# Regrouped small-parameter loads, attention normalisation moved from GpSimd to ScalarE, and a new schedule for the modulation multiply-accumulates

A Trainium2 kernel in raw Bass, reviewed for correctness before it was run.

## The reference

~~~python
import jax, jax.numpy as jnp
from jax import lax
import numpy as np
D_MODEL = 1024
BATCH = 1
SEQ = 512
DEPTH = 2
N_EVEN = (DEPTH + 1) // 2
N_ODD = DEPTH // 2
EPS = 1e-6
N_MOD = 6
ATTN_WIDTH = D_MODEL // 2
HEAD_DIM = 64
N_HEADS = ATTN_WIDTH // HEAD_DIM
Q_PER_KV = 4
N_KV_HEADS = N_HEADS // Q_PER_KV
KV_WIDTH = N_KV_HEADS * HEAD_DIM
WINDOW = 128
BLOCK = 128
CONV_WIDTH = D_MODEL - ATTN_WIDTH
CONV_K = 3
IN_WIDTH = ATTN_WIDTH + 2 * KV_WIDTH + 3 * CONV_WIDTH
SPLITS = (ATTN_WIDTH,
          ATTN_WIDTH + KV_WIDTH,
          ATTN_WIDTH + 2 * KV_WIDTH,
          ATTN_WIDTH + 2 * KV_WIDTH + CONV_WIDTH,
          ATTN_WIDTH + 2 * KV_WIDTH + 2 * CONV_WIDTH)
MIX_OUT_WIDTH = ATTN_WIDTH + CONV_WIDTH
POOL_SIZES = (2, 4, 8, 16)
N_POOL_GROUPS = len(POOL_SIZES)
POOL_GROUP = D_MODEL // N_POOL_GROUPS
N_EXPERTS = 16
N_EXPERT_GROUPS = 4
EXPERTS_PER_GROUP = N_EXPERTS // N_EXPERT_GROUPS
TOP_K = 2
EXPERT_FF = 256
kernel_name = "hybrid_swa_conv_pool_grouped_moe_adaln"
def rms_norm(x, g):
    xf = x.astype(jnp.float32)
    y = xf * lax.rsqrt(jnp.mean(xf * xf, axis=-1, keepdims=True) + EPS)
    return (y * g.astype(jnp.float32)).astype(x.dtype)
def alibi_slopes(n):
    return 2.0 ** (-8.0 * (jnp.arange(n, dtype=jnp.float32) + 1.0) / n)
def sliding_window_attention(q, k, v, sinks):
    b, s, _ = q.shape
    nb = s // BLOCK
    qb = q.reshape(b, nb, BLOCK, N_KV_HEADS, Q_PER_KV, HEAD_DIM).astype(jnp.float32)
    kb = k.reshape(b, nb, BLOCK, N_KV_HEADS, HEAD_DIM).astype(jnp.float32)
    vb = v.reshape(b, nb, BLOCK, N_KV_HEADS, HEAD_DIM).astype(jnp.float32)
    def with_prev(t):
        prev = jnp.pad(t, ((0, 0), (1, 0), (0, 0), (0, 0), (0, 0)))[:, :nb]
        return jnp.concatenate([prev, t], axis=2)
    kk, vv = with_prev(kb), with_prev(vb)
    scores = jnp.einsum('bnqkgd,bnskd->bnkgqs', qb, kk) * (HEAD_DIM ** -0.5)
    dist = (jnp.arange(BLOCK)[:, None] + BLOCK) - jnp.arange(2 * BLOCK)[None, :]
    in_window = (dist >= 0) & (dist < WINDOW)
    has_prev = (jnp.arange(nb)[:, None, None] > 0) | (jnp.arange(2 * BLOCK) >= BLOCK)[None, None, :]
    mask = in_window[None] & has_prev
    slopes = alibi_slopes(N_HEADS).reshape(N_KV_HEADS, Q_PER_KV)
    scores = scores - slopes[:, :, None, None] * dist.astype(jnp.float32)
    scores = jnp.where(mask[None, :, None, None], scores, -jnp.inf)
    sink = sinks.astype(jnp.float32).reshape(N_KV_HEADS, Q_PER_KV)[None, None, :, :, None]
    m = jnp.maximum(scores.max(axis=-1), sink)
    p = jnp.exp(scores - m[..., None])
    denom = p.sum(axis=-1) + jnp.exp(sink - m)
    out = jnp.einsum('bnkgqs,bnskd->bnqkgd', p, vv)
    out = out / jnp.transpose(denom, (0, 1, 4, 2, 3))[..., None]
    return out.reshape(b, s, ATTN_WIDTH).astype(q.dtype)
def short_conv_mixer(b_gate, c_gate, xv, w):
    u = c_gate * xv
    y = lax.conv_general_dilated(u, w[:, None, :].astype(u.dtype), window_strides=(1,),
                                 padding=[(CONV_K - 1, 0)],
                                 dimension_numbers=('NWC', 'WIO', 'NWC'),
                                 feature_group_count=CONV_WIDTH)
    return b_gate * y
def multiscale_pool_mixer(h, w_pool, scale):
    b, s, d = h.shape
    hf = h.astype(jnp.float32)
    csum = jnp.cumsum(hf, axis=1)
    pos = jnp.arange(1, s + 1, dtype=jnp.float32)
    outs = []
    for g, w in enumerate(POOL_SIZES):
        sl = slice(g * POOL_GROUP, (g + 1) * POOL_GROUP)
        cg = csum[..., sl]
        lag = jnp.pad(cg, ((0, 0), (w, 0), (0, 0)))[:, :s]
        mean = (cg - lag) / jnp.minimum(pos, float(w))[None, :, None]
        outs.append(mean - hf[..., sl])
    pooled = jnp.stack(outs, axis=2)
    mixed = jnp.einsum('bsgc,gce->bsge', pooled, w_pool.astype(jnp.float32)).reshape(b, s, d)
    return (mixed * scale.astype(jnp.float32)).astype(h.dtype)
def grouped_moe(h, w_router, b_router, w_gate, w_up, w_down):
    b, s, d = h.shape
    t = h.reshape(b * s, d)
    scores = jax.nn.sigmoid(jnp.dot(t.astype(jnp.float32), w_router.astype(jnp.float32)))
    biased = (scores + b_router.astype(jnp.float32)).reshape(-1, N_EXPERT_GROUPS, EXPERTS_PER_GROUP)
    group_score = lax.top_k(biased, TOP_K)[0].sum(axis=-1)
    best_group = jnp.argmax(group_score, axis=-1)
    in_group = best_group[:, None] == jnp.arange(N_EXPERT_GROUPS)[None, :]
    masked = jnp.where(in_group[:, :, None], biased, -jnp.inf).reshape(-1, N_EXPERTS)
    _, idx = lax.top_k(masked, TOP_K)
    wts = jnp.take_along_axis(scores, idx, axis=-1)
    wts = wts / wts.sum(axis=-1, keepdims=True)
    gates = jnp.sum(jax.nn.one_hot(idx, N_EXPERTS, dtype=jnp.float32) * wts[..., None], axis=1)
    out = jnp.zeros((b * s, d), jnp.float32)
    for e in range(N_EXPERTS):
        hid = jax.nn.silu(t @ w_gate[e]) * (t @ w_up[e])
        out = out + gates[:, e:e + 1] * (hid @ w_down[e]).astype(jnp.float32)
    return out.reshape(b, s, d).astype(h.dtype)
def setup_inputs(seed: int = 0) -> dict:
    key = jax.random.key(seed)
    ks = jax.random.split(key, 20)
    f32 = jnp.float32
    nrm = lambda k, shape, sc: jax.random.normal(k, shape, f32) * sc
    return {
        "x": nrm(ks[0], (BATCH, SEQ, D_MODEL), 1.0),
        "c": nrm(ks[1], (BATCH, D_MODEL), 1.0),
        "w_ada": nrm(ks[2], (DEPTH, D_MODEL, N_MOD * D_MODEL), 0.5 * D_MODEL ** -0.5),
        "b_ada": nrm(ks[3], (DEPTH, N_MOD * D_MODEL), 0.02),
        "norm_mix": 1.0 + nrm(ks[4], (DEPTH, D_MODEL), 0.05),
        "norm_ffn": 1.0 + nrm(ks[5], (DEPTH, D_MODEL), 0.05),
        "w_in": nrm(ks[6], (N_EVEN, D_MODEL, IN_WIDTH), D_MODEL ** -0.5),
        "w_out": nrm(ks[7], (N_EVEN, MIX_OUT_WIDTH, D_MODEL), MIX_OUT_WIDTH ** -0.5),
        "sinks": nrm(ks[8], (N_EVEN, N_HEADS), 0.5),
        "conv_w": nrm(ks[9], (N_EVEN, CONV_K, CONV_WIDTH), CONV_K ** -0.5),
        "w_pool": nrm(ks[10], (N_ODD, N_POOL_GROUPS, POOL_GROUP, POOL_GROUP), POOL_GROUP ** -0.5),
        "pool_scale": 1.0 + nrm(ks[11], (N_ODD, D_MODEL), 0.1),
        "w_router": nrm(ks[12], (D_MODEL, N_EXPERTS), D_MODEL ** -0.5),
        "b_router": nrm(ks[13], (N_EXPERTS,), 0.01),
        "w_gate": nrm(ks[14], (DEPTH, N_EXPERTS, D_MODEL, EXPERT_FF), D_MODEL ** -0.5),
        "w_up": nrm(ks[15], (DEPTH, N_EXPERTS, D_MODEL, EXPERT_FF), D_MODEL ** -0.5),
        "w_down": nrm(ks[16], (DEPTH, N_EXPERTS, EXPERT_FF, D_MODEL), EXPERT_FF ** -0.5),
        "norm_final": 1.0 + nrm(ks[17], (D_MODEL,), 0.05),
    }
def reference(x, c, w_ada, b_ada, norm_mix, norm_ffn, w_in, w_out, sinks, conv_w,
              w_pool, pool_scale, w_router, b_router, w_gate, w_up, w_down, norm_final):
    cond = jax.nn.silu(c)
    h = x
    for layer in range(DEPTH):
        mod = cond @ w_ada[layer] + b_ada[layer]
        sh1, sc1, g1, sh2, sc2, g2 = [m[:, None, :] for m in jnp.split(mod, N_MOD, axis=-1)]
        u = rms_norm(h, norm_mix[layer]) * (1 + sc1) + sh1
        j = layer // 2
        if layer % 2 == 0:
            proj = u @ w_in[j]
            q, k, v, bg, cg, xv = jnp.split(proj, SPLITS, axis=-1)
            attn = sliding_window_attention(q, k, v, sinks[j])
            conv = short_conv_mixer(bg, cg, xv, conv_w[j])
            mix = jnp.concatenate([attn, conv], axis=-1) @ w_out[j]
        else:
            mix = multiscale_pool_mixer(u, w_pool[j], pool_scale[j])
        h = h + g1 * mix
        u = rms_norm(h, norm_ffn[layer]) * (1 + sc2) + sh2
        h = h + g2 * grouped_moe(u, w_router, b_router, w_gate[layer], w_up[layer], w_down[layer])
    return rms_norm(h, norm_final)
_drawn_inputs = setup_inputs
def setup_inputs(seed=0):
    import zlib
    import numpy as np
    out = dict(_drawn_inputs(seed))
    spreads = {}
    factors = {'sinks': 3.131}
    for name, (base, spread) in spreads.items():
        noise = np.random.default_rng([zlib.crc32(name.encode()), seed]).standard_normal(out[name].shape)
        drawn = base * np.exp(spread * noise) if base else spread * noise
        out[name] = __import__('jax').numpy.asarray(drawn.astype(out[name].dtype))
    for name, factor in factors.items():
        out[name] = (out[name] * factor).astype(out[name].dtype)
    return out
~~~

## The kernel before

This version passed the check below.

Parts that the change does not touch are left out, as marked.

~~~python
from contextlib import ExitStack
import concourse.bass as bass
from concourse import mybir
F32 = mybir.dt.float32
BF16 = mybir.dt.bfloat16
I32 = mybir.dt.int32
U32 = mybir.dt.uint32
ALU = mybir.AluOpType
ACT = mybir.ActivationFunctionType
AX = mybir.AxisListType
P = 128
SEQ, D = 512, 1024
T = SEQ // P
KD = D // P
LAYERS = 2
EPS = 1e-6
MODW = 6 * D
PIECES = [(l, a) for l in range(LAYERS) for a in range(6) if l or a > 1]
NPC = len(PIECES)
ABUF = 5
PAIRS = KD // 2
HD, HEADS, KVH = 64, 8, 2
GH = HEADS // KVH
AW = HEADS * HD
K0, V0, B0, C0, X0 = AW, AW + 128, AW + 256, AW + 256 + 512, AW + 256 + 1024
CC = 4
E, EG, EPG, FF = 16, 4, 4, 256
NSLOT = 4
FAR = 4096.0
HEAD_AT = [[kv * GH + 2 * (g % 2) + g // 2 for g in range(GH)] for kv in range(KVH)]
ATT_U = T * KVH
TABLE = [(0,), (1,), (2, 3)]
TABLES = len(TABLE)
TC = 5
HEAD = 1
ROUNDS = SEQ // P - 1
C_ID, C_BEF, C_DIST, C_SLOT, C_ONE, C_TOK, C_JLT, C_FST, C_PICK, C_END = (
    0, 128, 256, 512, 640, 768, 776, 792, 796, 797)
POOL_MAX = 16
M_IN, M_FIRST, M_WIDE, M_END = 0, P + POOL_MAX, P + POOL_MAX, 2 * (P + POOL_MAX)
def trunk(nc, x, c, w_ada, b_ada, norm_mix, norm_ffn, w_in, w_out, sinks, conv_w, w_pool, pool_scale,
          w_router, b_router, w_gate, w_up, w_down, norm_final, consts, pool_mats, out, mod_dram, xhat_dram, h_dram):
    ctx = ExitStack()
    with ctx:
        ctx.enter_context(nc.allow_non_contiguous_dma(reason="vectors of 1024 channels, 128k + p at partition p"))
        def sb(name, shape, dt=F32):
            return ctx.enter_context(nc.sbuf_tensor(name, shape, dt))
        def sem(name):
            return ctx.enter_context(nc.semaphore(name))
# ... lines 50 to 54 left out
        SLOT = 3 * KD * FF
        ring = sb("ring", [P, 3 * SLOT])
        WQKV, WC = KD * B0, KD * 512
# ... lines 58 to 61 left out
        WO_EARLY = WQKV // D
# ... lines 63 to 79 left out
        WORK = 42 * 256
# ... lines 81 to 95 left out
        PAIR = KD * 512
# ... lines 97 to 145 left out
        psA = ctx.enter_context(nc.psum_tensor("psA", [P, 1024], F32))
        ps2 = ctx.enter_context(nc.psum_tensor("ps2", [P, 512], F32))
        ps3 = ctx.enter_context(nc.psum_tensor("ps3", [P, 512], F32))
        ps4 = ctx.enter_context(nc.psum_tensor("ps4", [P, 512], F32))
        ps5 = ctx.enter_context(nc.psum_tensor("ps5", [P, 512], F32))
        psY = ctx.enter_context(nc.psum_tensor("psY", [P, 1024], F32))
# ... lines 152 to 154 left out
        gu_ps = [ps3, ps4]
        tile_ps = [ps3, ps4]
        first_ps = [psY[:, 0:512], psY[:, 512:1024], psA[:, 0:512], psA[:, 512:1024], ps2[:, :], ps3[:, :]]
        const_in = sem("const_in")
        x_in = [sem(f"x_in{t}") for t in range(T)]
        c_in, small_in = sem("c_in"), sem("small_in")
        eps_ready, brow_clear = sem("eps_ready"), sem("brow_clear")
        ada_in = [sem(f"ada_in{b}") for b in range(ABUF)]
        bias_in = sem("bias_in")
        vrow_in, vcol_banked, condb_ready = sem("vrow_in"), sem("vcol_banked"), sem("condb_ready")
        first_in = [sem(f"first_in{q}{half}") for q in range(PAIRS - 1) for half in "ab"]
        first_read, first_row, first_col = sem("first_read"), sem("first_row"), sem("first_col")
        win_in = {part: sem(f"win_in_{part}") for part in (0, 1, 2, 3, "c", "x", "b")}
        wout_in = sem("wout_in")
        wpool_in = sem("wpool_in")
# ... lines 170 to 193 left out
        negmax_ready, exp_done = sem("negmax_ready"), sem("exp_done")
        rden_ready, prob_ready = sem("rden_ready"), sem("prob_ready")
        probT_banked, probT_ready = sem("probT_banked"), sem("probT_ready")
        att_banked, att_ready = sem("att_banked"), sem("att_ready")
# ... lines 198 to 217 left out
        ov_link = [sem(f"ov_link{l}") for l in range(LAYERS)]
        ov_tab = [sem(f"ov_tab{l}") for l in range(LAYERS)]
        ov_idx = [sem(f"ov_idx{l}") for l in range(LAYERS)]
        ov_xg = [sem(f"ov_xg{l}") for l in range(LAYERS)]
        ov_xb = [sem(f"ov_xb{l}") for l in range(LAYERS)]
        ov_xT = [sem(f"ov_xT{l}") for l in range(LAYERS)]
        ov_gu = [sem(f"ov_gu{l}") for l in range(LAYERS)]
        ov_sil = [sem(f"ov_sil{l}") for l in range(LAYERS)]
        ov_hid = [sem(f"ov_hid{l}") for l in range(LAYERS)]
        ov_hb = [sem(f"ov_hb{l}") for l in range(LAYERS)]
        ov_hT = [sem(f"ov_hT{l}") for l in range(LAYERS)]
        ov_dn = [sem(f"ov_dn{l}") for l in range(LAYERS)]
        ov_y = [sem(f"ov_y{l}") for l in range(LAYERS)]
        ov_out = [sem(f"ov_out{l}") for l in range(LAYERS)]
        ov_through = [sem(f"ov_through{l}") for l in range(LAYERS)]
        N_SMALL = 10
        PROJ = [("q", i) for i in range(4)] + [("k", 0), ("v", 0)] + [(n, i) for i in range(CC) for n in "cxb"]
        ACT_SIDE = {"q", "k", "v", "c"}
        act_before = [sum(n in ACT_SIDE for n, _ in PROJ[:m]) for m in range(len(PROJ) + 1)]
        BESIDE = [([7], [8]), ([9], [10]), ([11], [12]), ([13], [14]), ([15], [16]), ([17], [])] + [([], [])] * 3
        LAG = 2
        PLACES = [8, 12] + [3] * 18 + [2, 2, 2] + [0] * 6
        assert sum(PLACES) == NPC * KD
        def place_macs(i):
            at = sum(PLACES[:i])
            return range(at, at + PLACES[i])
        def place_totals(i):
            def summed(i):
                if i < 2:
                    return max(i, 0)
                return NPC if i == len(PLACES) - 1 else sum(PLACES[:i - LAG + 1]) // KD
            return range(summed(i - 1), summed(i))
        def unit_places(u, q, what):
            return what(2 + 3 * u + q)
        LOADS = {0: ("c", C0), KD: ("x", X0), KD + 4: ("b", B0)}
        WO_AT = [5 * KD, 8 * KD]
        def mod_waits(eng, n):
# ... lines 255 to 288 left out
        def _(sp):
# ... lines 290 to 324 left out
            for q in range(PAIRS):
                if q == 3:
                    sp.wait_ge(first_read, 1)
                src = w_ada[0].rearrange("(p j) (a n) -> p j a n", j=KD, n=D)[:, :, 0:2, q * 2 * P:(q + 1) * 2 * P]
                for half in range(2):
                    for a in range(2):
                        sp.dma_start(first_w[q][:, 4 * half:4 * half + 4, a], src[:, 4 * half:4 * half + 4, a]
                                     ).then_inc(first_in[2 * (q % 3) + half], 16)
                sp.dma_start(win_qkv[:, 2 * q:2 * q + 2, :], wsrc[:, 2 * q:2 * q + 2, 0:B0]).then_inc(win_in[q], 16)
# ... lines 334 to 350 left out
            sp.dma_start(pmat, pool_mats).then_inc(wpool_in, 16)
            sp.dma_start(psc, pool_scale.partition_broadcast(P).rearrange("p a d -> p (a d)")).then_inc(wpool_in, 16)
            for l in range(LAYERS):
                for t in range(T):
# ... lines 355 to 384 left out
        def _(pool):
            def load_cols(s):
                l, half = s // 2, s % 2
                mod_waits(pool, PIECES.index((l, 3 * half + 1)))
                off = 3 * half * D
                for a in range(s == 2, 2):
                    src = mod_dram[l, off + a * D:off + (a + 1) * D]
                    src = src.rearrange("(k p) -> p k", p=P) if s == 2 else src.rearrange("(p k) -> p k", k=KD)
                    pool.dma_start(modc[:, s, a, :], src).then_inc(modc_in[s], 16)
            def load_gate(l, half):
                off = (3 * half + 2) * D
                mod_waits(pool, PIECES.index((l, 3 * half + 2)))
                pool.dma_start(gbc[:, :] if half else gmix[l], mod_dram[l:l + 1, off:off + D].partition_broadcast(P)
                               .rearrange("p a d -> p (a d)")).then_inc(gbc_in, 16)
            pool.wait_ge(first_read, PAIRS - 1)
            for kv in range(KVH):
                for odd in range(2):
                    src = sinks[:, kv * GH + odd:(kv + 1) * GH:2].partition_broadcast(P).rearrange("p a e -> p (a e)")
                    pool.dma_start(snk[:, 0, kv * GH + 2 * odd:kv * GH + 2 * odd + 2], src).then_inc(small_in, 16)
            pool.dma_start(cvw[:, :, :], conv_w[0].rearrange("j (c p) -> p j c", p=P)).then_inc(small_in, 16)
            pool.dma_start(wr[:, :, :], w_router.rearrange("(p k) e -> p k e", k=KD)).then_inc(small_in, 16)
            pool.dma_start(brb[:, :], b_router.rearrange("(a e) -> a e", a=1).partition_broadcast(P)
                           .rearrange("p a e -> p (a e)")).then_inc(small_in, 16)
            for s in range(1, 4):
                src = (norm_ffn if s % 2 else norm_mix)[s // 2]
                src = src.rearrange("(k p) -> p k", p=P) if s == 2 else src.rearrange("(p k) -> p k", k=KD)
                pool.dma_start(normc[:, s, :], src).then_inc(small_in, 16)
            load_gate(0, 0)
            for u in range(ATT_U):
                b = u // KVH
                pool.wait_ge(rden_ready, u + 1)
                lo = 0 if b else P
                part = prob[:, u % 2, :, lo:]
                pool.tensor_tensor(part, part, sm[:, u % 2, 4, :].unsqueeze(2).broadcast_to([P, GH, 256 - lo]),
                                   ALU.mult).then_inc(prob_ready, 1)
            for l in range(LAYERS):
                if l == 0:
                    load_cols(1)
                pool.wait_ge(h_ready, T * (l + 1))
                load_gate(l, 1)
                if l:
                    pool.dma_start(nfin, norm_final.rearrange("(a d) -> a d", a=1).partition_broadcast(P)
                                   .rearrange("p a d -> p (a d)")).then_inc(nfin_in, 16)
                if l == 0:
                    load_cols(2)
                    load_cols(3)
                    mod_waits(pool, NPC - 1)
                    load_gate(1, 0)
                if l == 0:
                    pool.memset(xg[:, :, :], 0.0).then_inc(xg_clear, 1)
# ... lines 435 to 479 left out
                            compute_op=ALU.add).then_inc(ov_out[l], 16)
        @block.scalar
        def _(act):
            alink = [0]
            def link(ins):
                alink[0] += 1
                ins.then_inc(link_act, 1)
                act.wait_ge(link_act, alink[0])
            act.sem_inc(hT_ready, HEAD)
            act.dma_start(craw[:, :], c[0].rearrange("(p k) -> p k", k=KD)).then_inc(c_in, 16)
            act.dma_start(cst[:, :], consts).then_inc(const_in, 16)
            act.wait_ge(c_in, 16)
            act.activation(cond[:, :], craw[:, :], ACT.Silu).then_inc(cond_ready, 1)
            act.dma_start(vrow[0:2 * KD, :], b_ada[0:1, 0:2 * D].rearrange("a (r n) -> (a r) n", n=P)
                          ).then_inc(vrow_in, 16)
            act.dma_start(vrow[2 * KD:3 * KD, :], norm_mix[0:1].rearrange("a (r n) -> (a r) n", n=P)
                          ).then_inc(vrow_in, 16)
            def ada_out(n):
                b, (l, a) = n % 2, PIECES[n]
                act.wait_ge(ada_sum, n + 1)
                if n >= 2:
                    act.wait_ge(mod_stored[b], 16 * (n // 2))
                act.activation(mrow[0:2 * 32, b, :], ps5[0:2 * 32, :], ACT.Copy).then_inc(row_copied, 1)
                act.wait_ge(row_copied, n + 1)
                act.dma_start(mod_dram[l:l + 1, a * D:(a + 1) * D].rearrange("l (r n) -> (l r) n", r=2),
                              mrow[0:2 * 32:32, b, :]).then_inc(mod_stored[b], 16)
            def root_ahead():
                act.activation(idle[:, 0:1], eps[:, 0:1], ACT.Sqrt)
            def norm(s, t):
                if s == 0:
                    if t == 0:
# ... lines 511 to 517 left out
                link(act.activation(junk, h[:, t, :], ACT.Square, accum_out=ss[:, t:t + 1]))
                act.activation(rstd[:, t:t + 1], ss[:, t:t + 1], ACT.Sqrt, bias=eps[:, 0:1], scale=1.0 / D
                               ).then_inc(std_done, 1)
            def raw_half(t):
                act.wait_ge(uT_banked, 2 * t + 1)
                act.activation(uT[:, 0:KD // 2, t * P:(t + 1) * P],
                               first_ps[2 * t % 6].rearrange("p (k s) -> p k s", k=KD // 2), ACT.Copy
                               ).then_inc(uT_act, 1)
            def first_rows(q):
                act.wait_ge(first_read, q + 1)
                if q >= 2:
                    act.wait_ge(first_col, q - 1)
                act.activation(mrow[:, q % 2, :], ps5[:, :], ACT.Copy).then_inc(first_row, 1)
            def spread(s, t):
                if t == 0:
                    act.wait_ge(scl_ready, PAIRS + s)
                act.wait_ge(tile_banked, 2 * (s // 2 * T + t) + 1)
                for k in range(KD // 2):
                    ins = act.activation(uT[:, k, t * P:(t + 1) * P], tile_ps[0][:, k * P:(k + 1) * P], ACT.Identity,
                                         scale=scl[:, s, k:k + 1], bias=modc[:, s, 0, k:k + 1])
                ins.then_inc(uT_act, 1)
            def spread_pool(half):
                if half == 0:
                    act.wait_ge(scl_ready, PAIRS + 2)
                for q in (0, 2):
                    k = half * KD // 2 + q
                    act.wait_ge(pool_banked, k + 1)
                    act.activation(pooled[:, k, :], pool_ps[half][q], ACT.Identity, scale=scl[:, 2, k:k + 1]
                                   ).then_inc(pooled_act, 1)
            for t in range(T):
# ... lines 548 to 553 left out
            def empty(m):
# ... lines 555 to 565 left out
                else:
                    dst = cuT[:, i, :]
                act.activation(dst, bank, ACT.Copy).then_inc(proj_act, 1)
                if name == "k":
                    act.wait_ge(proj_act, act_before[m + 1])
                    act.dma_start(kswap[HD:P], kT[0:HD]).then_inc(kswap_in, 16)
                    act.dma_start(kswap[0:HD], kT[HD:P]).then_inc(kswap_in, 16)
            def exps(u):
                b, pb = u // KVH, u % 2
                act.wait_ge(negmax_ready, u + 1)
                lo = 0 if b else P
                for g in range(GH):
                    act.activation(prob[:, pb, g, lo:], prob[:, pb, g, lo:], ACT.Exp, scale=HD ** -0.5,
                                   bias=sm[:, pb, 1, g:g + 1], accum_out=sm[:, pb, 2, g:g + 1])
                act.activation(sm[:, pb, 3, :], sm[:, pb, 5, :], ACT.Exp).then_inc(exp_done, 1)
            def empty_probT(u):
                b = u // KVH
                act.wait_ge(probT_banked, u + 1)
                if u:
                    act.wait_ge(att_banked, u)
                if b:
                    act.activation(probT[:, 0, :], ps2[:, :], ACT.Copy)
                act.activation(probT[:, 1, :], ps3[:, :], ACT.Copy).then_inc(probT_ready, 1)
            def empty_att(b):
                act.wait_ge(att_banked, KVH * (b + 1))
                act.activation(attnT[:, :, b * P:(b + 1) * P], ps4[:, :].rearrange("p (c s) -> p c s", c=4),
                               ACT.Copy).then_inc(att_ready, 1)
            for m in range(7):
                empty(m)
            for n in place_totals(1):
                ada_out(n)
            for u in range(ATT_U + 1):
                if u:
                    empty_probT(u - 1)
                if u < ATT_U:
                    exps(u)
                for n in unit_places(u, 0, place_totals):
                    ada_out(n)
                for m in BESIDE[u][0]:
                    empty(m)
                if u and u % KVH == 0:
                    empty_att(u // KVH - 1)
                for n in unit_places(u, 1, place_totals):
                    ada_out(n)
                for m in BESIDE[u][1]:
                    empty(m)
                for n in unit_places(u, 2, place_totals):
                    ada_out(n)
            def expert_loop(l):
                def xT_half(e, j, i):
                    act.wait_ge(xT_banked, l * E + e + 1)
                    for k in range(KD // 2):
                        ins = act.activation(xgT[:, j % 2, k, :], turned_ps(e)[:, k * P:(k + 1) * P], ACT.Identity,
                                             scale=scl[:, 2 * l + 1, k:k + 1], bias=modc[:, 2 * l + 1, 0, k:k + 1])
                    ins.then_inc(xT_act, 1)
                def silu(e, j, i):
                    act.wait_ge(gu_done, l * E + e + 1)
                    act.activation(sil[:, j % 2, :], gu_ps[j % 2][:, 0:FF], ACT.Silu).then_inc(sil_ready, 1)
                def body(e, j, i):
# ... lines 625 to 629 left out
                    act.wait_ge(dn_done, HEAD + l * E + e)
                    act.activation(hT.rearrange("p a s -> p (a s)"), ps2[:, 0:2 * P], ACT.Copy).then_inc(hT_ready, 1)
                    if not static or e + 2 < E:
                        act.wait_ge(gu_done, l * E + e + 1)
# ... lines 634 to 641 left out
                with act.If(most > P):
                    with act.Fori(0, ROUNDS * E) as n:
                        act.wait_ge(ov_xb[l], n + 1)
                        for k in range(KD):
                            ins = act.activation(xgT[:, 0, k, :], psA[:, k * P:(k + 1) * P], ACT.Identity,
                                                 scale=scl[:, 2 * l + 1, k:k + 1],
                                                 bias=modc[:, 2 * l + 1, 0, k:k + 1])
                        ins.then_inc(ov_xT[l], 1)
                        act.wait_ge(ov_gu[l], n + 1)
                        act.activation(sil[:, 0, :], ps3[:, 0:FF], ACT.Silu).then_inc(ov_sil[l], 1)
                        act.wait_ge(ov_hb[l], n + 1)
                        act.activation(hT.rearrange("p a s -> p (a s)"), ps2[:, 0:2 * P], ACT.Copy
                                       ).then_inc(ov_hT[l], 1)
            for l in range(LAYERS):
# ... lines 656 to 684 left out
        def _(dve):
# ... lines 686 to 690 left out
            def ada_mul(n):
# ... lines 692 to 700 left out
                dve.scalar_tensor_tensor(total, adaw[:, n % ABUF, :], cond[:, k:k + 1], total if k else brow[:, :],
                                         ALU.mult, ALU.add).then_inc(mac_step, 1)
            def norm(s, t):
                dve.wait_ge(std_done, s * T + t + 1)
                link(dve.reciprocal(rstd[:, t:t + 1], rstd[:, t:t + 1]))
                dve.tensor_scalar(xhat[:, t, :], h[:, t, :], rstd[:, t:t + 1], None, ALU.mult
                                  ).then_inc(xhat_ready, 1)
            def scales(s):
                dve.wait_ge(modc_in[s], 16 if s == 2 else 32)
                dve.scalar_tensor_tensor(scl[:, s, :], modc[:, s, 1, :], 1.0, normc[:, s, :], ALU.add, ALU.mult
                                         ).then_inc(scl_ready, 1)
                dve.wait_ge(scl_ready, PAIRS + s)
            def raw_half(t):
                dve.wait_ge(uT_banked, 2 * t + 2)
                dve.tensor_copy(uT[:, KD // 2:KD, t * P:(t + 1) * P],
                                first_ps[(2 * t + 1) % 6].rearrange("p (k s) -> p k s", k=KD // 2)
                                ).then_inc(uT_dve, 1)
            def first_bias():
                dve.wait_ge(vcol_banked, 1)
                dve.tensor_copy(modc[:, 0, :, :], ps4[:, 32:32 + 2 * KD].rearrange("p (a k) -> p a k", a=2))
                link(dve.tensor_copy(normc[:, 0, :], ps4[:, 32 + 2 * KD:32 + 3 * KD]))
            def first_pair(q):
                ks = slice(2 * q, 2 * q + 2)
                dve.wait_ge(first_col, q + 1)
                link(dve.tensor_tensor(modc[:, 0, :, ks], modc[:, 0, :, ks],
                                       ps4[:, 4 * q:4 * q + 4].rearrange("p (a k) -> p a k", a=2), ALU.add))
                dve.scalar_tensor_tensor(scl[:, 0, ks], modc[:, 0, 1, ks], 1.0, normc[:, 0, ks], ALU.add, ALU.mult
                                         ).then_inc(scl_ready, 1)
                dve.wait_ge(scl_ready, q + 1)
                if q == 0:
                    dve.wait_ge(uT_act, T)
                    dve.wait_ge(uT_dve, T)
                for k in range(2 * q, 2 * q + 2):
                    dve.tensor_scalar(uT[:, k, :], uT[:, k, :], scl[:, 0, k:k + 1], modc[:, 0, 0, k:k + 1],
                                      ALU.mult, ALU.add).then_inc(uT_ready, 1)
            def spread(s, t):
                dve.wait_ge(tile_banked, 2 * (s // 2 * T + t) + 2)
                for q in range(KD // 2):
                    k = KD // 2 + q
                    ins = dve.tensor_scalar(uT[:, k, t * P:(t + 1) * P], tile_ps[1][:, q * P:(q + 1) * P],
                                            scl[:, s, k:k + 1], modc[:, s, 0, k:k + 1], ALU.mult, ALU.add)
                ins.then_inc(uT_dve, 1)
            def mix_in(t):
                dve.wait_ge(mix_banked, t + 1)
                link(dve.tensor_tensor(mixt[:, t % 2, :], mix_ps[t][:, :], gmix[0], ALU.mult))
                dve.tensor_tensor(h[:, t, :], h[:, t, :], mixt[:, t % 2, :], ALU.add
                                  ).then_inc(h_ready, 1)
            def spread_pool(half):
                for q in (1, 3):
                    k = half * KD // 2 + q
                    dve.wait_ge(pool_banked, k + 1)
                    dve.tensor_scalar(pooled[:, k, :], pool_ps[half][q], scl[:, 2, k:k + 1], None, ALU.mult
                                      ).then_inc(pooled_dve, 1)
            def pool_in(half, t):
                dve.wait_ge(mix_banked, T + half * T + t + 1)
                part = h[:, t, half * 512:(half + 1) * 512]
                ins = dve.tensor_tensor(part, part, pool_ps[half][t], ALU.add)
                if half:
                    ins.then_inc(h_ready, 1)
# ... lines 760 to 763 left out
            dve.wait_ge(cond_ready, 1)
            dve.tensor_copy(condb, cond[:, :].unsqueeze(2).broadcast_to([P, KD, 32])).then_inc(condb_ready, 1)
            dve.wait_ge(const_in, 16)
            dve.tensor_copy(cstb[:, 0:P], before)
            dve.tensor_copy(cstb[:, P:2 * P], ones).then_inc(cstb_ready, 1)
            first_bias()
            for t in range(T):
                norm(0, t)
                if t:
                    raw_half(t - 1)
            raw_half(T - 1)
            for q in range(PAIRS):
                if q == PAIRS - 1:
                    for n in place_macs(0):
                        ada_mul(n)
                first_pair(q)
            for n in place_macs(1):
                ada_mul(n)
            dve.wait_ge(small_in, 16 * N_SMALL)
            link(dve.tensor_scalar(snk[:, 1, :], snk[:, 0, :], HD ** 0.5, None, ALU.mult))
            def empty(m):
                name, i = PROJ[m]
                if name in ACT_SIDE:
                    return
                dve.wait_ge(proj_ready, m + 1)
                bank = psY[:, (m % 2) * 512:(m % 2 + 1) * 512]
                if name == "x":
                    dve.wait_ge(proj_act, act_before[m])
                    ins = dve.tensor_tensor(cuT[:, i, :], cuT[:, i, :], bank, ALU.mult)
                    ins.then_inc(proj_dve, 1)
                    dve.wait_ge(proj_dve, m - act_before[m] + 1)
                    link(dve.tensor_scalar(convT[:, i, :], cuT[:, i, :], cvw[:, 2, i:i + 1], None, ALU.mult))
                    for back in (1, 2):
                        link(dve.scalar_tensor_tensor(convT[:, i, back:], cuT[:, i, 0:SEQ - back],
                                                      cvw[:, 2 - back, i:i + 1], convT[:, i, back:],
                                                      ALU.mult, ALU.add))
                else:
                    dve.tensor_tensor(convT[:, i, :], convT[:, i, :], bank, ALU.mult).then_inc(proj_dve, 1)
            def soften(u):
                b, kv, pb = u // KVH, u % KVH, u % 2
                lo = 0 if b else P
                dve.wait_ge(scores_ready, u + 1)
                if u >= 2:
                    dve.wait_ge(probT_banked, u - 1)
                for g in range(GH):
                    slope = 2.0 ** (-8.0 * (HEAD_AT[kv][g] + 1) / HEADS)
                    ins = dve.scalar_tensor_tensor(prob[:, pb, g, lo:], cst[:, C_DIST + lo:C_DIST + 256],
                                                   -slope * HD ** 0.5, psA[:, g * 256 + lo:(g + 1) * 256],
                                                   ALU.mult, ALU.add)
                ins.then_inc(scores_read, 1)
                dve.wait_ge(scores_read, u + 1)
                link(dve.tensor_reduce(sm[:, pb, 0, :], prob[:, pb, :, lo:], AX.X, ALU.max))
                link(dve.tensor_tensor(sm[:, pb, 0, :], sm[:, pb, 0, :], snk[:, 1, kv * GH:(kv + 1) * GH], ALU.max))
                link(dve.tensor_scalar(sm[:, pb, 1, :], sm[:, pb, 0, :], -(HD ** -0.5), None, ALU.mult))
                dve.tensor_tensor(sm[:, pb, 5, :], sm[:, pb, 1, :], snk[:, 0, kv * GH:(kv + 1) * GH], ALU.add
                                  ).then_inc(negmax_ready, 1)
            def divide(u):
                pb = u % 2
                dve.wait_ge(exp_done, u + 1)
                link(dve.tensor_tensor(sm[:, pb, 2, :], sm[:, pb, 2, :], sm[:, pb, 3, :], ALU.add))
                dve.reciprocal(sm[:, pb, 4, :], sm[:, pb, 2, :]).then_inc(rden_ready, 1)
            for u in range(ATT_U):
                if u == ATT_U - 1:
                    dve.wait_ge(gbc_in, 16)
                    mix_in(0)
# ... lines 829 to 948 left out
            def expert_loop(l, one_hots, table):
# ... lines 950 to 986 left out
                with dve.If(most > P):
                    dve.wait_ge(y_out[1], 8 * E * (l + 1))
                    with dve.Fori(0, ROUNDS) as r:
                        dve.wait_ge(ov_link[l], HEAD + r * (1 + 2 * E))
                        dve.tensor_scalar(posm, posm, float(-P), None, ALU.add).then_inc(ov_link[l], 1)
                        with dve.Fori(0, E) as e:
# ... lines 993 to 1001 left out
                            base = r * (1 + 2 * E) + 1 + 2 * e
                            dve.tensor_copy(ovtab[:, 0:TC], ps4[:, 0:TC]).then_inc(ov_link[l], 1)
                            dve.wait_ge(ov_link[l], HEAD + base + 1)
                            dve.scalar_tensor_tensor(ovtok, ovtab[:, 0:1], FAR, ovtab[:, 1:2], ALU.add, ALU.add)
# ... lines 1006 to 1018 left out
            for l in range(LAYERS):
# ... lines 1020 to 1041 left out
                if l == 0:
# ... lines 1043 to 1046 left out
                    dve.tensor_tensor(w4, w4, gmix[1].rearrange("p (g n) -> p g n", g=4).unsqueeze(2)
                                      .broadcast_to([P, 4, 2, 256]), ALU.mult).then_inc(wpool_ready, 1)
            dve.wait_ge(nfin_in, 16)
            for t in range(T):
# ... lines 1051 to 1055 left out
        def _(pe):
# ... lines 1057 to 1066 left out
            def first_turn(t):
                pe.wait_ge(xhat_ready, t + 1)
                for half in range(2):
# ... lines 1070 to 1072 left out
                    for q in range(KD // 2):
                        k = half * KD // 2 + q
                        ins = pe.transpose(first_ps[at0 % 6][:, q * P:(q + 1) * P], xhat[:, t, k * P:(k + 1) * P],
                                           ident)
                    ins.then_inc(uT_banked, 1)
            def first_strips(q):
# ... lines 1079 to 1086 left out
            def first_cols(q):
                pe.wait_ge(first_row, q + 1)
                for i in range(4):
                    ins = pe.matmul(ps4[:, 4 * q + i:4 * q + i + 1], mrow[:, q % 2, i * P:(i + 1) * P],
                                    cst[:, C_PICK:C_PICK + 1], start=True, stop=True)
                ins.then_inc(first_col, 1)
# ... lines 1093 to 1109 left out
            def turn_tile(s, t):
# ... lines 1111 to 1113 left out
                for half in range(2):
                    turned_wait(s, t, half)
                    for q in range(KD // 2):
                        src = xhat[:, t, :].rearrange("p (a k) -> p k a", k=KD)[:, half * KD // 2 + q, :]
                        ins = pe.transpose(tile_ps[half][:, q * P:(q + 1) * P], src, ident)
                    ins.then_inc(tile_banked, 1)
            def turned_wait(s, t, half):
# ... lines 1121 to 1137 left out
                            ins.then_inc(pool_banked, 1)
            def logits(s, t):
                if s == 1 and t == 0:
                    pe.wait_ge(small_in, 16 * N_SMALL)
                done = (1 + s // 2) * T + t + 1
                pe.wait_ge(uT_act, done)
                pe.wait_ge(uT_dve, done)
                for k in range(KD):
                    ins = pe.matmul(ps2[:, t * E:(t + 1) * E], uT[:, k, t * P:(t + 1) * P], wr[:, k, :],
                                    start=(k == 0), stop=(k == KD - 1))
                ins.then_inc(logits_ready, 1)
            for q in (dn_done, hT_banked, *ov_dn):
                pe.sem_inc(q, HEAD)
            pe.wait_ge(const_in, 16)
            keep_clock(1, ps5[:, :])
            pe.wait_ge(vrow_in, 32)
            pe.transpose(ps4[:, 32:32 + 3 * KD], vrow[0:3 * KD, :], ident[0:3 * KD, 0:3 * KD]).then_inc(vcol_banked, 1)
            for t in range(T):
                first_turn(t)
            pe.wait_ge(condb_ready, 1)
            first_strips(0)
            first_cols(0)
            for k in range(0, KD, 2):
                first_product(k, range(6))
                if k + 2 < KD:
                    first_strips(k // 2 + 1)
                first_product(k + 1, range(2))
                if k + 2 < KD:
                    first_cols(k // 2 + 1)
                first_product(k + 1, range(2, 6))
            def project(m):
                name, i = PROJ[m]
# ... lines 1170 to 1180 left out
            def scores(u):
                b, kv = u // KVH, u % KVH
                if u == 0:
                    pe.wait_ge(proj_act, 6)
                    pe.wait_ge(kswap_in, 32)
                if u:
                    pe.wait_ge(scores_read, u)
                lo = 0 if b else P
                for g in (0, 2, 1, 3):
                    odd, i = g // 2, g % 2
                    rows = slice(odd * HD, (odd + 1) * HD)
                    ins = pe.matmul(psA[:, g * 256 + lo:(g + 1) * 256], qT[rows, kv * 2 + i, b * P:(b + 1) * P],
                                    (kT if odd == kv else kswap)[rows, (b - 1) * P + lo:(b + 1) * P],
                                    start=True, stop=True)
                ins.then_inc(scores_ready, 1)
            def turn_prob(u):
                b = u // KVH
                pe.wait_ge(prob_ready, u + 1)
                if u:
                    pe.wait_ge(probT_ready, u)
                for kb in range(0 if b else 1, 2):
                    for g in range(GH):
                        ins = pe.transpose((ps3 if kb else ps2)[:, g * P:(g + 1) * P],
                                           prob[:, u % 2, g, kb * P:(kb + 1) * P], ident)
                ins.then_inc(probT_banked, 1)
            def attend(u):
                b, kv = u // KVH, u % KVH
                pe.wait_ge(probT_ready, u + 1)
                if kv == 0 and b:
                    pe.wait_ge(att_ready, b)
                for i in range(2):
                    for kb in range(0 if b else 1, 2):
                        for odd in range(2):
                            g = 2 * odd + i
                            dst = ps4[odd * HD:(odd + 1) * HD, (kv * 2 + i) * P:(kv * 2 + i + 1) * P]
                            ins = pe.matmul(dst, vtok[:, b - 1 + kb, kv * HD:(kv + 1) * HD],
                                            probT[:, kb, g * P:(g + 1) * P], start=(kb == 0 or b == 0), stop=(kb == 1))
                ins.then_inc(att_banked, 1)
            def mix_half(t, a, qs=range(8)):
# ... lines 1220 to 1223 left out
                if a == 0:
# ... lines 1225 to 1227 left out
                    if t == 2:
                        pe.wait_ge(scores_read, ATT_U)
                for q in qs:
                    lhs = attnT[:, q, t * P:(t + 1) * P] if q < 4 else convT[:, q - 4, t * P:(t + 1) * P]
# ... lines 1232 to 1398 left out
_INS = ['x', 'c', 'w_ada', 'b_ada', 'norm_mix', 'norm_ffn', 'w_in', 'w_out', 'sinks', 'conv_w', 'w_pool', 'pool_scale',
# ... lines 1400 to 1433 left out
def kernel(**inputs):
# ... lines 1435 to 1439 left out
    for name in _INS:
        a = _np.ascontiguousarray(inputs[name])
        arrays[f"in_{name}_dram"] = a
        args.append(nc.dram_tensor(f"in_{name}_dram", a.shape, mybir.dt.from_np(a.dtype), kind="ExternalInput").ap())
    arrays["constants"] = _constants()
    args.append(nc.dram_tensor("constants", (P, C_END), F32, kind="ExternalInput").ap())
    arrays["pool_matrices"] = _pool_matrices()
    args.append(nc.dram_tensor("pool_matrices", (P, 4, M_END), F32, kind="ExternalInput").ap())
    args.append(nc.dram_tensor("out_dram", (1, SEQ, D), F32, kind="ExternalOutput").ap())
    args.append(nc.dram_tensor("mod_dram", (LAYERS, MODW), F32, kind="Internal").ap())
    args.append([nc.dram_tensor(f"xhat_dram{l}", (SEQ, D), F32, kind="Internal").ap() for l in range(LAYERS)])
    args.append([nc.dram_tensor(f"h_dram{l}", (SEQ, D), F32, kind="Internal").ap() for l in range(LAYERS)])
# ... lines 1452 to 1454 left out
~~~

## The change

The change cuts the number of small strided DMAs. The mixer norm weights and conv taps ride along in the early row load and its PE transpose, and the sinks arrive in one broadcast that VectorE permutes. The division of the attention probabilities moves from GpSimd to ScalarE as a per-partition scale. The modulation multiply-accumulates are redistributed over the attention units through a new `PLACES` table, with fewer before the last first-layer pair and a longer tail.

~~~diff
--- before.py
+++ after.py
@@ -229,15 +229,16 @@
         ov_dn = [sem(f"ov_dn{l}") for l in range(LAYERS)]
         ov_y = [sem(f"ov_y{l}") for l in range(LAYERS)]
         ov_out = [sem(f"ov_out{l}") for l in range(LAYERS)]
         ov_through = [sem(f"ov_through{l}") for l in range(LAYERS)]
-        N_SMALL = 10
+        N_SMALL = 5
+        V_MIX, V_CONV, V_ROWS = 2 * KD, 4 * KD, 4 * KD + 3 * CC
         PROJ = [("q", i) for i in range(4)] + [("k", 0), ("v", 0)] + [(n, i) for i in range(CC) for n in "cxb"]
         ACT_SIDE = {"q", "k", "v", "c"}
         act_before = [sum(n in ACT_SIDE for n, _ in PROJ[:m]) for m in range(len(PROJ) + 1)]
         BESIDE = [([7], [8]), ([9], [10]), ([11], [12]), ([13], [14]), ([15], [16]), ([17], [])] + [([], [])] * 3
         LAG = 2
-        PLACES = [8, 12] + [3] * 18 + [2, 2, 2] + [0] * 6
+        PLACES = [5, 15] + [3, 3, 2] * 6 + [3, 2, 2, 2, 2, 1] + [0] * 3
         assert sum(PLACES) == NPC * KD
         def place_macs(i):
             at = sum(PLACES[:i])
             return range(at, at + PLACES[i])
@@ -396,28 +397,17 @@
                 mod_waits(pool, PIECES.index((l, 3 * half + 2)))
                 pool.dma_start(gbc[:, :] if half else gmix[l], mod_dram[l:l + 1, off:off + D].partition_broadcast(P)
                                .rearrange("p a d -> p (a d)")).then_inc(gbc_in, 16)
             pool.wait_ge(first_read, PAIRS - 1)
-            for kv in range(KVH):
-                for odd in range(2):
-                    src = sinks[:, kv * GH + odd:(kv + 1) * GH:2].partition_broadcast(P).rearrange("p a e -> p (a e)")
-                    pool.dma_start(snk[:, 0, kv * GH + 2 * odd:kv * GH + 2 * odd + 2], src).then_inc(small_in, 16)
-            pool.dma_start(cvw[:, :, :], conv_w[0].rearrange("j (c p) -> p j c", p=P)).then_inc(small_in, 16)
+            pool.dma_start(snk[:, 1, :], sinks.partition_broadcast(P).rearrange("p a e -> p (a e)")
+                           ).then_inc(small_in, 16)
             pool.dma_start(wr[:, :, :], w_router.rearrange("(p k) e -> p k e", k=KD)).then_inc(small_in, 16)
             pool.dma_start(brb[:, :], b_router.rearrange("(a e) -> a e", a=1).partition_broadcast(P)
                            .rearrange("p a e -> p (a e)")).then_inc(small_in, 16)
-            for s in range(1, 4):
-                src = (norm_ffn if s % 2 else norm_mix)[s // 2]
-                src = src.rearrange("(k p) -> p k", p=P) if s == 2 else src.rearrange("(p k) -> p k", k=KD)
-                pool.dma_start(normc[:, s, :], src).then_inc(small_in, 16)
+            for s in (1, 3):
+                pool.dma_start(normc[:, s, :], norm_ffn[s // 2].rearrange("(p k) -> p k", k=KD)
+                               ).then_inc(small_in, 16)
             load_gate(0, 0)
-            for u in range(ATT_U):
-                b = u // KVH
-                pool.wait_ge(rden_ready, u + 1)
-                lo = 0 if b else P
-                part = prob[:, u % 2, :, lo:]
-                pool.tensor_tensor(part, part, sm[:, u % 2, 4, :].unsqueeze(2).broadcast_to([P, GH, 256 - lo]),
-                                   ALU.mult).then_inc(prob_ready, 1)
             for l in range(LAYERS):
                 if l == 0:
                     load_cols(1)
                 pool.wait_ge(h_ready, T * (l + 1))
@@ -491,9 +481,10 @@
             act.wait_ge(c_in, 16)
             act.activation(cond[:, :], craw[:, :], ACT.Silu).then_inc(cond_ready, 1)
             act.dma_start(vrow[0:2 * KD, :], b_ada[0:1, 0:2 * D].rearrange("a (r n) -> (a r) n", n=P)
                           ).then_inc(vrow_in, 16)
-            act.dma_start(vrow[2 * KD:3 * KD, :], norm_mix[0:1].rearrange("a (r n) -> (a r) n", n=P)
+            act.dma_start(vrow[V_MIX:V_CONV, :], norm_mix.rearrange("l (r n) -> (l r) n", n=P)).then_inc(vrow_in, 16)
+            act.dma_start(vrow[V_CONV:V_ROWS, :], conv_w[0].rearrange("j (c n) -> (j c) n", n=P)
                           ).then_inc(vrow_in, 16)
             def ada_out(n):
                 b, (l, a) = n % 2, PIECES[n]
                 act.wait_ge(ada_sum, n + 1)
@@ -577,8 +568,15 @@
                 for g in range(GH):
                     act.activation(prob[:, pb, g, lo:], prob[:, pb, g, lo:], ACT.Exp, scale=HD ** -0.5,
                                    bias=sm[:, pb, 1, g:g + 1], accum_out=sm[:, pb, 2, g:g + 1])
                 act.activation(sm[:, pb, 3, :], sm[:, pb, 5, :], ACT.Exp).then_inc(exp_done, 1)
+            def share(u):
+                act.wait_ge(rden_ready, u + 1)
+                lo = 0 if u // KVH else P
+                for g in range(GH):
+                    ins = act.activation(prob[:, u % 2, g, lo:], prob[:, u % 2, g, lo:], ACT.Copy,
+                                         scale=sm[:, u % 2, 4, g:g + 1])
+                ins.then_inc(prob_ready, 1)
             def empty_probT(u):
                 b = u // KVH
                 act.wait_ge(probT_banked, u + 1)
                 if u:
@@ -602,8 +600,10 @@
                 for n in unit_places(u, 0, place_totals):
                     ada_out(n)
                 for m in BESIDE[u][0]:
                     empty(m)
+                if u < ATT_U:
+                    share(u)
                 if u and u % KVH == 0:
                     empty_att(u // KVH - 1)
                 for n in unit_places(u, 1, place_totals):
                     ada_out(n)
@@ -717,9 +717,11 @@
                                 ).then_inc(uT_dve, 1)
             def first_bias():
                 dve.wait_ge(vcol_banked, 1)
                 dve.tensor_copy(modc[:, 0, :, :], ps4[:, 32:32 + 2 * KD].rearrange("p (a k) -> p a k", a=2))
-                link(dve.tensor_copy(normc[:, 0, :], ps4[:, 32 + 2 * KD:32 + 3 * KD]))
+                dve.tensor_copy(cvw[:, :, :], ps4[:, 32 + V_CONV:32 + V_ROWS].rearrange("p (j c) -> p j c", j=3))
+                link(dve.tensor_copy(normc[:, 0:3:2, :],
+                                     ps4[:, 32 + V_MIX:32 + V_CONV].rearrange("p (l k) -> p l k", l=2)))
             def first_pair(q):
                 ks = slice(2 * q, 2 * q + 2)
                 dve.wait_ge(first_col, q + 1)
                 link(dve.tensor_tensor(modc[:, 0, :, ks], modc[:, 0, :, ks],
@@ -779,8 +781,10 @@
                 first_pair(q)
             for n in place_macs(1):
                 ada_mul(n)
             dve.wait_ge(small_in, 16 * N_SMALL)
+            link(dve.tensor_copy(snk[:, 0, :].rearrange("p (v o i) -> p v o i", v=KVH, o=2),
+                                 snk[:, 1, :].rearrange("p (v i o) -> p v o i", v=KVH, o=2)))
             link(dve.tensor_scalar(snk[:, 1, :], snk[:, 0, :], HD ** 0.5, None, ALU.mult))
             def empty(m):
                 name, i = PROJ[m]
                 if name in ACT_SIDE:
@@ -1149,10 +1153,10 @@
             for q in (dn_done, hT_banked, *ov_dn):
                 pe.sem_inc(q, HEAD)
             pe.wait_ge(const_in, 16)
             keep_clock(1, ps5[:, :])
-            pe.wait_ge(vrow_in, 32)
-            pe.transpose(ps4[:, 32:32 + 3 * KD], vrow[0:3 * KD, :], ident[0:3 * KD, 0:3 * KD]).then_inc(vcol_banked, 1)
+            pe.wait_ge(vrow_in, 48)
+            pe.transpose(ps4[:, 32:32 + V_ROWS], vrow[0:V_ROWS, :], ident[0:V_ROWS, 0:V_ROWS]).then_inc(vcol_banked, 1)
             for t in range(T):
                 first_turn(t)
             pe.wait_ge(condb_ready, 1)
             first_strips(0)
~~~

## The check

The check is the build for the chip, then a run in the instruction-level simulator with its race detector on. The run must end, and the outputs must be finite and agree with the reference within bounds. The ways it can end:

A. it passes
B. a data race: two accesses to the same memory (SBUF, PSUM or DRAM) that nothing orders, a PSUM bank conflict among them
C. a semaphore race: a wait that different increments can meet, or an increment or clear that is not ordered with a wait and can change what the wait sees
D. deadlock or hang: instructions wait on each other for ever, whether the build finds the cycle, the simulator stops, or the run times out
E. NaN or inf turns up in an output or on the way
F. wrong values: finite, but they differ from the reference by more than the check allows
G. a read of memory that was never written or still holds another tile's data, or an access out of bounds
H. the build refuses the kernel: no space, an operand or instruction that the hardware rules do not allow, or a check of the builder such as low-precision accumulation
I. the chip stops the program with an error

## The review, before the run

**Schedule table, least trusted.** The new `PLACES` has 2 + 18 + 6 + 3 = 29 entries and sums to 20 + 48 + 12 = 80 = `NPC * KD`, so the assert holds. `place_macs` still partitions 0..79.

`place_totals` does not partition 0..9:
- `summed(1)` is hard-wired to 1 by `if i < 2: return max(i, 0)`.
- `summed(2)` is `sum(PLACES[:1]) // KD`. That was 8 // 8 = 1 and is now 5 // 8 = 0.
- `summed(3)` is 20 // 8 = 2.

So `place_totals(1)` is `range(0, 1)`, `place_totals(2)` is `range(1, 0)`, which is empty, and `place_totals(3)` is `range(0, 2)`. Piece 0 is emitted twice. `summed` is monotone from there on.

On ScalarE, `ada_out(0)` runs before unit 0 and again at its second place. The second call is guarded by nothing:
- `act.wait_ge(ada_sum, n + 1)` asks for 1, already reached.
- `if n >= 2: act.wait_ge(mod_stored[b], ...)` is skipped. The copy into `mrow[0:2 * 32, 0, :]` can overwrite bytes that the first store DMA is still reading.
- `act.wait_ge(row_copied, n + 1)` asks for 1, met by the first call. The second DMA can therefore read `mrow` before the second copy has finished.
- Both DMAs write the same `mod_dram` row unordered. `load_gate(0, 0)` on GpSimd may read that row after the first store completes, while the second is writing.

Nothing else on ScalarE's path up to there waits for `mod_stored[0]`. The old GpSimd multiply came after `load_gate(0, 0)` and fed `prob_ready`. It is gone, so even that indirect path cannot help.

PE's use of the table is not shown. If it follows `place_totals`, it sums piece 0 again into `ps5`, perhaps while VectorE reuses the accumulator, since MACs 16–19 (piece 2) are in place 1. `ada_sum` then runs one ahead. If PE does not repeat, the `mrow` and `mod_dram` conflicts remain.

There is also a semaphore hazard: two DMAs in flight share `mod_stored[0]`. The Trainium skill's "DMA: Bandwidth & Descriptors" page warns that a threshold can then be met by a mixture of completions. The `mrow` overwrite happens before that second DMA is even issued, so a data race should be reported first. Undetected, the wrong contents would reach the gate.

**Small loads.** The DMAs are sinks 1, `wr` 1, `brb` 1 and `normc` 2. That is 5 = `N_SMALL`, and the waits use the full 80. Safe.

**Row load.** Three DMAs match `pe.wait_ge(vrow_in, 48)`. `V_ROWS` = 44, so the transpose fills `ps4[:, 32:76]`, clear of `first_cols` in columns 0..15. The allocation of `vrow` is not shown. The explicit `vrow[0:3 * KD, :]` slices suggest more than 24 partitions; a small build risk stays.

**Layouts.** Conv rows are j*4 + c, giving `cvw[p, j, c]` as before. `norm_mix` rows l*8 + k land in `normc[:, 0:3:2, :]`, slots 0 and 2, with channel 128k + p, as the old DMA gave for slot 2. The linked third copy follows the other two in VectorE order. Safe.

**Sinks.** Output index 4v + 2o + i takes input 4v + 2i + o, the same permutation as the four old DMAs. The link orders the copy before `snk[:, 1, :]` is overwritten. Safe.

**`share`.** It waits for `rden_ready`, covers the same columns and increments `prob_ready` once per unit. The same engine wrote `prob`, and the wait also implies `exp_done`. A Copy with a pointer scale should build. VectorE's exact place for `divide(u)` is not shown, so a small deadlock chance remains; the visible c, x, b order gives no cycle.

**MAC pacing.** MAC 24 stays in place 3, as before. MACs 32, 40 and 48 fall in places 6, 9 and 12, and the sums they need come by places 5, 8 and 11. The table is sound apart from its first entry.

Chances: A 4%, B 80%, C 7%, D 3%, E 0.5%, F 2.5%, G 1%, H 1.5%, I 0.5%.

Forecast: B.

## The result

The version failed with a data race.

~~~text
RaceCondition: Single-core race (core 0)
READ(acc) without proper synchronization with prior op WRITE(acc) which is DVE instruction #53, but this READ is only synchronized with DVE instructions through #44.
Prior Instruction I-1783 : DVE TensorScalarPtr wait:S[ada_in1]>=64 out=[dt.float32@acc_set:[[2048, 128], [1, 1024]]] in=[dt.float32@adaw_set+1024:[[5120, 128], [1, 1024]], dt.float32@cond_set:[[8, 128], [1, 1]], dt.float32@brow_set:[[1024, 128], [1, 1024]]] op0=AluOpType.mult reverse0=False op1=AluOpType.add reverse1=False apply_transpose=False is_tensor_scalar_addr=False is_scalar_tensor_tensor=True is_tensor_tensor_scan=False negate_second_output=False  update:S[mac_step]++1
Current Instruction I-3328 :  PE Matmult wait:S[mac_step]>=8 out=[dt.float32@ps5_set:[[512, 32], [1, 512]]] in=[dt.float32@acc_set:[[2048, 128], [1, 512]], dt.float32@cst_set+640:[[797, 128], [1, 32]]] start_tensor_calc=True stop_tensor_calc=True tile_size=(128, 32) tile_position=(0, 0) 
~~~

## The repair

A later version passed the same check. Against the failing version:

~~~diff
--- before.py
+++ after.py
@@ -240,19 +240,19 @@
         PLACES = [5, 15] + [3, 3, 2] * 6 + [3, 2, 2, 2, 2, 1] + [0] * 3
         assert sum(PLACES) == NPC * KD
         def place_macs(i):
             at = sum(PLACES[:i])
             return range(at, at + PLACES[i])
         def place_totals(i):
             def summed(i):
                 if i < 2:
                     return max(i, 0)
-                return NPC if i == len(PLACES) - 1 else sum(PLACES[:i - LAG + 1]) // KD
+                return NPC if i == len(PLACES) - 1 else max(1, sum(PLACES[:i - LAG + 1]) // KD)
             return range(summed(i - 1), summed(i))
         def unit_places(u, q, what):
             return what(2 + 3 * u + q)
         LOADS = {0: ("c", C0), KD: ("x", X0), KD + 4: ("b", B0)}
         WO_AT = [5 * KD, 8 * KD]
         def mod_waits(eng, n):
             for q in (n, n - 1):
                 eng.wait_ge(mod_stored[q % 2], 16 * (q // 2 + 1))
         def loop_experts(eng, body, first=0):
~~~

## Why

**The fault.** `place_totals(i)` returns `range(summed(i - 1), summed(i))`. The pieces are visited once each only if `summed` never decreases. Its first values come from a fixed rule, `if i < 2: return max(i, 0)`, so `summed(1)` is 1 whatever the table says. From `i = 2` it is `sum(PLACES[:i - LAG + 1]) // KD`, except at the last index, where it is `NPC`.

With the old `PLACES[0] = 8`, `summed(2)` was 8 // 8 = 1 and met the fixed value. The change sets `PLACES[0] = 5`, so `summed(2)` is 0, and `summed(3)` is 20 // 8 = 2.

- `place_totals(1)` is `range(0, 1)`: piece 0.
- `place_totals(2)` is `range(1, 0)`: nothing.
- `place_totals(3)` is `range(0, 2)`: piece 0 again, then piece 1.

The assert `sum(PLACES) == NPC * KD` still holds, because it checks only the number of multiply-accumulates (MACs).

**How the message arises.** The flagged matmul waits for `mac_step` >= 8, which is the wait for piece 0, and reads the first buffer of `acc`.

The VectorE write uses `cond` column 0 and `brow`, so it starts a piece: its number is a multiple of 8. It reads `adaw` at offset 1024, slot 1 of `ABUF = 5`, so its number leaves 1 when divided by 5. Within 80 MACs only 16 and 56 fit. The wait `ada_in1` >= 64 fits the fourth load of that slot (1, 6, 11, 16), at 16 per load. So this is MAC 16, the first of piece 2, which reuses piece 0's buffer.

The instruction numbers agree. Place 1 runs MACs 5 to 19 in a row. If #44 is MAC 7, then MAC 16 is nine later, #53.

So MAC 16 had already overwritten `acc` when PE read it for piece 0, with only MACs 0 to 7 known to be done. MAC 16 was in place 1 before the change too, and that version passed. What is new in the printed ranges is a second visit to piece 0, in place 3, so the flagged read is taken to be that one.

**The repair.** The only changed line is `max(1, sum(PLACES[:i - LAG + 1]) // KD)`. Now `summed(2)` is 1, `place_totals(2)` is `range(1, 1)`, and `place_totals(3)` is `range(1, 2)`. The later values do not decrease and end at 10, so each piece is summed exactly once.

This is a cure. It removes the repeated sum itself, and on ScalarE it removes the repeated `ada_out(0)` with its unguarded `mrow` and `mod_dram` writes. No wait is added.

The row load, the transpose of `V_ROWS` rows, the sink permutation, `N_SMALL = 5`, `share` and the new table all stay as they were and pass. Apart from the table, whose first entry made `summed(2)` fall to 0, they had no part in this failure.

**Not settled.** PE's summing code and whatever guard `ada_mul` has for the buffer are left out. The message shows the wait and the read, but not whether the extra sum also raised `ada_sum`. The ScalarE conflicts do not appear in the message, which names one race.

## On a chip

It could well do harm on a chip: PE could sum piece 2's partial products as piece 0, and the repeated `ada_out(0)` may store the result over layer 0's mixer gate in `mod_dram`. This rests on the code and on the Trainium skill's "Trainium Architecture — The Big Picture" page, which calls unsynchronised concurrent access to the same memory a real hazard; not run on a chip.

## The review in hindsight

The review was right in letter and in cause. What decided it was evaluating `summed` at the seam: "That was 8 // 8 = 1 and is now 5 // 8 = 0", followed by writing out the three ranges and seeing piece 0 twice.

One weakness is real. It ranked the ScalarE `mrow` overwrite first and treated PE's repeat as a conditional: "If it follows `place_totals`, it sums piece 0 again into `ps5`, perhaps while VectorE reuses the accumulator". The tool reported that PE read of `acc` against MAC 16, which falls in the range "MACs 16–19 (piece 2) are in place 1" that the review had named. PE's code is left out, so the caution about it was fair.

## What to carry to other kernels

When a schedule table drives cumulative ranges, evaluate the cumulative function at every index where a special case meets the general formula. Check that it starts at zero, ends at the item count and never decreases: when it rises again after a fall, the ranges name the same items a second time. An assert on the table's total does not show this: here it held at 80 while the places named piece 0 twice. A repeated consumer passes its old threshold at once, so it can read a buffer the producer has already begun to refill.
